# A change to a kernel

A Trainium2 kernel in raw Bass. Each change is traced through the code before it is run; then its result is given, and at the end why.

## The inputs

From the reference program:

~~~python
D_MODEL = 1024
BATCH = 1
SEQ = 512
DEPTH = 2
N_MIXERS = 2
N_POOL_LAYERS = (DEPTH + 1) // 2
N_SSM_LAYERS = DEPTH // 2
RMS_EPS = 1e-5
POOL_WINDOWS = (2, 4, 8, 16)
N_POOL_GROUPS = len(POOL_WINDOWS)
POOL_GROUP = D_MODEL // N_POOL_GROUPS
SSM_EXPAND = 2
D_INNER = SSM_EXPAND * D_MODEL
HEAD_DIM = 64
N_HEADS = D_INNER // HEAD_DIM
N_GROUPS = 4
HEADS_PER_GROUP = N_HEADS // N_GROUPS
D_STATE = 128
CONV_K = 4
CHUNK = 128
CONV_DIM = D_INNER + 2 * N_GROUPS * D_STATE
IN_PROJ_DIM = D_INNER + CONV_DIM + N_HEADS
D_FF = 4 * D_MODEL
kernel_name = "pool_ssd_interleaved_hybrid"
_drawn_inputs = setup_inputs
def setup_inputs(seed: int = 0) -> dict:
    key = jax.random.key(seed)
    ks = jax.random.split(key, 20)
    f32 = jnp.float32
    nrm = lambda k, shape, scale: jax.random.normal(k, shape, f32) * scale
    x = jax.random.normal(ks[0], (BATCH, SEQ, D_MODEL), f32)
    norm_mix_g = 1.0 + nrm(ks[1], (DEPTH, D_MODEL), 0.05)
    norm_mlp_g = 1.0 + nrm(ks[2], (DEPTH, D_MODEL), 0.05)
    pool_w = nrm(ks[3], (N_POOL_LAYERS, N_POOL_GROUPS, POOL_GROUP, POOL_GROUP), POOL_GROUP ** -0.5)
    pool_b = nrm(ks[4], (N_POOL_LAYERS, D_MODEL), 0.02)
    pool_scale = 0.5 + nrm(ks[5], (N_POOL_LAYERS, D_MODEL), 0.05)
    ssm_w_in = nrm(ks[6], (N_SSM_LAYERS, D_MODEL, IN_PROJ_DIM), D_MODEL ** -0.5)
    ssm_conv_w = nrm(ks[7], (N_SSM_LAYERS, CONV_K, CONV_DIM), CONV_K ** -0.5)
    ssm_conv_b = nrm(ks[8], (N_SSM_LAYERS, CONV_DIM), 0.02)
    dt0 = jnp.exp(jax.random.uniform(ks[9], (N_SSM_LAYERS, N_HEADS), f32)
                  * (math.log(0.1) - math.log(0.001)) + math.log(0.001))
    ssm_dt_bias = dt0 + jnp.log(-jnp.expm1(-dt0))
    ssm_a_log = jnp.log(jax.random.uniform(ks[10], (N_SSM_LAYERS, N_HEADS), f32, 1.0, 16.0))
    ssm_d = 1.0 + nrm(ks[11], (N_SSM_LAYERS, N_HEADS), 0.1)
    ssm_norm_g = 1.0 + nrm(ks[12], (N_SSM_LAYERS, D_INNER), 0.05)
    ssm_w_out = nrm(ks[13], (N_SSM_LAYERS, D_INNER, D_MODEL), D_INNER ** -0.5)
    mlp_w1 = nrm(ks[14], (DEPTH, D_MODEL, D_FF), D_MODEL ** -0.5)
    mlp_w2 = nrm(ks[15], (DEPTH, D_FF, D_MODEL), D_FF ** -0.5)
    final_g = 1.0 + nrm(ks[16], (D_MODEL,), 0.05)
    return {"x": x, "norm_mix_g": norm_mix_g, "norm_mlp_g": norm_mlp_g,
            "pool_w": pool_w, "pool_b": pool_b, "pool_scale": pool_scale,
            "ssm_w_in": ssm_w_in, "ssm_conv_w": ssm_conv_w, "ssm_conv_b": ssm_conv_b,
            "ssm_dt_bias": ssm_dt_bias, "ssm_a_log": ssm_a_log, "ssm_d": ssm_d,
            "ssm_norm_g": ssm_norm_g, "ssm_w_out": ssm_w_out,
            "mlp_w1": mlp_w1, "mlp_w2": mlp_w2, "final_g": final_g}
def setup_inputs(seed=0):
    import zlib
    import numpy as np
    out = dict(_drawn_inputs(seed))
    spreads = {}
    factors = {'pool_b': 4.522, 'ssm_conv_b': 3.929}
    for name, (base, spread) in spreads.items():
        noise = np.random.default_rng([zlib.crc32(name.encode()), seed]).standard_normal(out[name].shape)
        drawn = base * np.exp(spread * noise) if base else spread * noise
        out[name] = __import__('jax').numpy.asarray(drawn.astype(out[name].dtype))
    for name, factor in factors.items():
        out[name] = (out[name] * factor).astype(out[name].dtype)
    return out
~~~

## The kernel

This version passes the check below. Parts that the changes do not touch are left out, as marked.

~~~python
from contextlib import ExitStack
import concourse.bass as bass
from concourse import mybir
from concourse.alu_op_type import AluOpType as ALU
F32 = mybir.dt.float32
F32R = mybir.dt.float32r
BF16 = mybir.dt.bfloat16
ACT = mybir.ActivationFunctionType
P = 128
TOK = 512
D_MODEL = 1024
KD = D_MODEL // P
D_FF = 4096
WINDOWS = (2, 4, 8, 16)
REACH = 16
HEADS, HD, GROUPS, CHUNKS, CONV_K = 32, 64, 4, 4, 4
HPG = HEADS // GROUPS
GT = HPG * HD // P
D_INNER = HEADS * HD
CONVS = GT + 2
EPS = 1e-5
N_SOFT = 7
U_POOL = 0
U_MLP0 = 2
BLK = 16
U_SSM = U_MLP0 + 64
U_GROUP = U_SSM + 7
PER_GROUP = GT + CONVS
U_OUT = U_SSM + 1 + 4 * PER_GROUP
U_MLP1 = U_OUT + 16
UNITS = U_MLP1 + 64
A_MLP0 = 2
A_SSM = A_MLP0 + 48
A_OUT = A_SSM + 1 + 4 * PER_GROUP
A_MLP1 = A_OUT + 16
COLS = {}
_at = 0
for _name, _n in (("g0", 8), ("g1", 8), ("g2", 8), ("g3", 8), ("gf", 8), ("pool_b", 8),
                  ("pool_scale", 8), ("conv_w", 96), ("conv_b", 24), ("norm_g", 16), ("skip", 16),
                  ("dt_bias", 32), ("a_log", 32)):
    COLS[_name] = _at
    _at += _n
N_PARAMS = _at
CHUNK_AFTER = {2:0,4:1,6:2,8:3}
CHUNK_AFTER_LAST = {2: 0, 4: 1, 5: 2, 6: 3}
T_GATE, T_SQ, T_NORM = 0, 1, (5, 6)
def tok_after(last):
    return 0
def build(nc, xt, x_tok, pooling, weights, params, consts, out_t):
    ctx = ExitStack()
    with ctx:
        sem = lambda name: ctx.enter_context(nc.semaphore(name))
        at = [nc.sbuf_base + 63 & ~63]
        def sb(name, shape, dtype=F32, offset=None):
            size = 4
            for n in shape[1:]:
                size *= n
            where = at[0] if offset is None else offset
            if offset is None:
                at[0] += size + 31 & ~31
            t = nc.alloc_sbuf_tensor_at(name, shape, dtype, offset=where)
            return t, where
        h, _ = sb("residual", [P, KD, TOK])
        xhi, _ = sb("x_hi", [P, KD, TOK], F32R)
        xhi_f = xhi[:, :, :].bitcast(F32)
        xlo, o_xlo = sb("x_lo", [P, KD, TOK], F32R)
        hg, _ = sb("scaled_residual", [P, KD, TOK], F32, o_xlo)
        act_hi, o_hi = sb("act_hi", [P, BLK, TOK], F32R)
        act_hi_f = act_hi[:, :, :].bitcast(F32)
        act_lo, o_lo = sb("act_lo", [P, BLK, TOK], F32R)
        yx, _ = sb("y_accumulated", [P, BLK, TOK], F32, o_lo)
        zs, _ = sb("z_silu", [P, BLK, TOK], F32, o_hi)
        xact, _ = sb("x_conv", [P, GT, TOK], F32, o_hi + 12 * TOK * 4)
        xn, _ = sb("x_token", [P, CHUNKS, D_MODEL], F32, o_hi)
        junk, _ = sb("x_token_squares", [P, D_MODEL], F32, o_lo)
        pools, _ = sb("pooling_matrices", [P, len(WINDOWS), 2 * (P + REACH)], F32, o_lo + 4 * D_MODEL)
        zeros, _ = sb("zeros", [P, TOK], BF16, o_lo + 4 * D_MODEL + 8 * len(WINDOWS) * (P + REACH))
        raw, _ = sb("w_raw", [P, 2, 1024])
        whi, _ = sb("w_hi", [P, 2, 1024], F32R)
        whi_f = whi[:, :, :].bitcast(F32)
        wlo, _ = sb("w_lo", [P, 2, 1024], F32R)
        prm, _ = sb("params", [P, N_PARAMS])
        cst, _ = sb("constants", [P, 3 * P])
        ones, upper, ident = (cst[:, i * P:(i + 1) * P] for i in range(3))
        r_tok, _ = sb("rstd_token", [P, CHUNKS])
        bias, _ = sb("pool_bias", [P, KD])
        tmp, _ = sb("tmp", [P, 2, TOK])
        sq, o_sq = sb("squares", [P, GT, TOK])
        ssq, _ = sb("square_sum", [P, TOK])
        rstd, _ = sb("rstd", [P, TOK])
        pre, _ = sb("conv_in", [P, CONV_K - 1 + TOK])
        bf, _ = sb("b_feature", [P, TOK])
        cf, _ = sb("c_feature", [P, GROUPS, TOK])
        xdt, _ = sb("x_dt", [P, CHUNKS, TOK])
        bt, _ = sb("b_token", [P, CHUNKS, P])
        cbm, _ = sb("cb_masked", [P, CHUNKS, P])
        dec, _ = sb("x_dt_decayed", [P, 2, TOK])
        mbuf, _ = sb("m", [P, 2, HPG * P])
        e2, _ = sb("decay_in", [P, 2, GT, P])
        state, _ = sb("state", [P, TOK])
        ytmp, _ = sb("y_tmp", [P, TOK])
        rg, _ = sb("group_rstd", [P, TOK])
        hd4 = [P, CHUNKS, HEADS]
        dtx, _ = sb("dt_x", hd4)
        neg_abs, _ = sb("dt_neg_abs", hd4)
        ex, _ = sb("dt_exp", hd4)
        mx, _ = sb("dt_max", hd4)
        rc, _ = sb("dt_rc", hd4)
        ser, _ = sb("dt_series", hd4)
        s2, _ = sb("dt_s2", hd4)
        dt_t, _ = sb("dt_token", hd4)
        adt, _ = sb("a_dt", hd4)
        exp_a, _ = sb("exp_a", [P, HEADS])
        cum, _ = sb("cumulated", [P, 2, CHUNKS * HEADS])
        acs_t = cum[:, 0, :]
        dend, _ = sb("decay_to_end", [P, CHUNKS * HEADS])
        cd, _ = sb("chunk_decay", [P, CHUNKS * HEADS])
        diag = sq[:, GT - 1, :]
        acs_f, _ = sb("a_cs_feature", [HEADS, TOK], F32, o_sq)
        eacs_f, _ = sb("exp_a_cs_feature", [HEADS, TOK], F32, o_sq + TOK * 4)
        assert at[0] <= nc.sbuf_usable_end, (at[0], nc.sbuf_usable_end)
        acs_dram = nc.dram_tensor("acs_scratch", [GROUPS, CHUNKS, HPG, P], F32).ap()
        eacs_dram = nc.dram_tensor("eacs_scratch", [GROUPS, CHUNKS, HPG, P], F32).ap()
        bank = [ctx.enter_context(nc.psum_tensor(f"bank{i}", [P, TOK], F32)) for i in range(8)]
        acc = bank[0:2]
        XT_BANK = (bank[2], bank[4], bank[5], bank[6])
        b_misc, b_yd, b_yo, b_st, b_stat = bank[3], bank[4], bank[5], bank[6], bank[7]
        x_landed = [sem(f"x_landed{m}") for m in range(KD)]
        xtok_landed = [sem(f"x_token_landed{c}") for c in range(CHUNKS)]
        pools_landed = sem("pooling_matrices_landed")
        sum_ready = sem("x_sums_ready")
        tok_mean = sem("x_mean_ready")
        tok_root = sem("x_root_ready")
        xn_ready = sem("x_token_normed")
        zeros_ready = sem("zeros_ready")
        mix_ready = sem("mix_ready")
        bias_ready = sem("pool_bias_ready")
        biased = sem("x_biased")
        biased_pool = sem("x_biased_pool")
        params_landed = sem("params_landed")
        consts_landed = sem("consts_landed")
        raw_landed = [sem("raw_landed0"), sem("raw_landed1")]
        hi_ready = sem("w_hi_ready")
        lo_ready = sem("w_lo_ready")
        wt_used = sem("w_used")
        acc_drained = sem("acc_drained")
        pool_added = sem("pool_added")
        h_done = sem("h_done")
        pooled_hi = sem("pooled_hi_ready")
        pooled_lo = sem("pooled_lo_ready")
        xhi_ready = sem("x_hi_ready")
        xlo_ready = sem("x_lo_ready")
        sq_ready = sem("sq_ready")
        ssq_added = sem("ssq_added")
        stat_ready = sem("stat_ready")
        stat_drained = sem("stat_drained")
        sqrt_done = sem("sqrt_done")
        inverted = sem("token_rstd_ready")
        recip_done = sem("recip_done")
        diag_ready = sem("rstd_diagonal_ready")
        spread_ready = sem("rstd_spread")
        pads_clear = sem("pads_clear")
        chain = sem("dve_chain")
        hid_sq_ready = sem("hidden_square_ready")
        hid_hi_ready = sem("hidden_hi_ready")
        hid_lo_ready = sem("hidden_lo_ready")
        conv_step = sem("conv_step")
        conv_ready = sem("conv_ready")
        silu_done = sem("silu_done")
        skip_ready = sem("skip_ready")
        dtt_ready = sem("dt_transposed")
        dt_na = sem("dt_neg_abs_ready")
        dt_exp = sem("dt_exp_ready")
        adt_ready = sem("adt_ready")
        cum_ready = sem("cum_ready")
        acsf_ready = sem("acs_f_ready")
        dend_in = sem("decay_exponent_ready")
        decays = sem("decays_ready")
        scratch = sem("scratch_written")
        tok_ready = sem("token_major_ready")
        xdt_ready = sem("x_dt_ready")
        cbm_ready = sem("cb_ready")
        bt_ready = sem("b_token_ready")
        dec_ready = sem("dec_ready")
        m_landed = [sem("m_landed0"), sem("m_landed1")]
        e_landed = [sem("e_landed0"), sem("e_landed1")]
        seg_step = sem("segment_step")
        seg_ready = sem("segment_ready")
        exp_done = sem("exp_done")
        m_ready = sem("m_ready")
        yd_ready = sem("y_diag_ready")
        yo_ready = sem("y_off_ready")
        st_ready = sem("state_ready")
        y_step = sem("y_step")
        y_done = sem("y_done")
        h_step = sem("state_step")
        state_ready = sem("state_updated")
        gated = sem("gated")
        yn_ready = sem("y_normed")
        yhi_ready = sem("y_hi_ready")
        ylo_ready = sem("y_lo_ready")
        hg_ready = sem("scaled_ready")
        out_ready = sem("out_ready")
        out_ready_pool = sem("out_ready_pool")
        out_written = sem("out_written")
        def col(name, i, n=1):
            return prm[:, bass.ds(COLS[name] + i, n)]
        prep_from = [None, None, (h_done, 8), (acc_drained, A_OUT + 8), (h_done, 24)]
        gains = ["g0", "g1", "g2", "g3", "gf"]
        sq_base = [None, 0, 8, 32, 40]
        add_base = [None, 1, 10, 31, 40]
        stat_of = [None, 0, 1, 6, 7]
        SSM_SQ, SSM_ADD, SSM_STAT = 16, 18, 2
        block = ctx.enter_context(nc.Block())
        @block.sync
        def _(sp):
            def load_weights(c, r=0):
                if c >= 2:
                    sp.wait_ge(lo_ready, 2 * (c - 1) + 2 * r)
                sp.dma_start(raw[:, c % 2, :], weights[bass.ds(c + r, 1), :, :].rearrange("a p n -> (a p) n")
                             ).then_inc(raw_landed[c % 2], 16)
            def load_acs(g, c):
                sp.dma_start(mbuf[:, c % 2, :],
                             acs_dram[bass.ds(g, 1), c, :, :].rearrange("g h t -> g (h t)")
                             .to_broadcast([P, HPG * P])).then_inc(m_landed[c % 2], 16)
            def load_exp_acs(g, c):
                heads = eacs_dram[bass.ds(g, 1), c, :, :].rearrange("g (i two) t -> g two i t", two=2)
                for half in range(2):
                    sp.dma_start(e2[64 * half:64 * half + 64, c % 2, :, :],
                                 heads[:, half, :, :].to_broadcast([64, GT, P])).then_inc(e_landed[c % 2], 16)
            for c in range(CHUNKS):
                sp.dma_start(xn[:, c, :], x_tok[c, :, :]).then_inc(xtok_landed[c], 16)
            load_weights(0)
            for m in range(KD):
                if m == 2:
                    load_weights(1)
                sp.dma_start(h[:, m, :], xt[m, :, :]).then_inc(x_landed[m], 16)
            sp.dma_start(cst[:, :], consts).then_inc(consts_landed, 16)
            with sp.Fori(0, (U_GROUP - 1) // 2 - 1) as i:
                load_weights(2, 2 * i)
                load_weights(3, 2 * i)
            load_weights(U_GROUP - 1)
            load_weights(U_GROUP)
            sp.wait_ge(acsf_ready, 1)
            sp.wait_ge(decays, 3)
            for g in range(GROUPS):
# ... lines 247 to 295 left out
        def _(act):
            act.dma_start(pools[:, :, :], pooling).then_inc(pools_landed, 16)
            act.dma_start(prm[:, :], params).then_inc(params_landed, 16)
            def round_half(c, half, r=0):
                if isinstance(r, int) and c + r >= UNITS:
                    return
                if half == 0:
                    act.wait_ge(raw_landed[c % 2], 16 * (c // 2 + 1) + 8 * r)
                if c >= 2:
                    act.wait_ge(wt_used, 2 * (c - 2) + half + 1 + 2 * r)
                part = slice(512 * half, 512 * half + 512)
                act.activation(whi[:, c % 2, part], raw[:, c % 2, part], ACT.Copy).then_inc(hi_ready, 1)
            def round_weights(c, r=0):
                round_half(c, 0, r)
                round_half(c, 1, r)
            def square(m, slot):
                act.activation(sq[:, slot, :], h[:, bass.ds(m, 1), :].rearrange("p a t -> p (a t)"),
                               ACT.Square).then_inc(sq_ready, 1)
# ... lines 314 to 326 left out
            def root(k, buf=r_tok):
                act.wait_ge(stat_drained, k + 1)
                act.activation(buf[:, :], buf[:, :], ACT.Sqrt).then_inc(sqrt_done, 1)
# ... lines 330 to 338 left out
            def pooled(m):
                act.wait_ge(mix_ready, m + 1)
                act.activation(xhi[:, m, :], bank[m][:, :], ACT.Copy, scale=col("g0", m)
                               ).then_inc(pooled_hi, 1)
            def add_bias(m):
                act.wait_ge(x_landed[m], 16)
                act.activation(h[:, m, :], h[:, m, :], ACT.Identity, bias=bias[:, m:m + 1]).then_inc(biased, 1)
# ... lines 346 to 378 left out
                    def down(i, r):
                        for e in range(4):
                            round_weights(u0 + 32 * blk + BLK + e + 2, r)
                            if blk == 1 and e % 2:
                                prepare(n_next, 2 * i + e // 2, e // 2, n_next == 4)
# ... lines 384 to 387 left out
            def silu(dst, slot):
                act.activation(dst, tmp[:, slot:slot + 1, :], ACT.Silu).then_inc(silu_done, 1)
            def conv_silu(g, q):
                act.wait_ge(conv_ready, CONVS * g + q + 1)
                dst = (bf[:, :].unsqueeze(1) if q == 0 else cf[:, bass.ds(g, 1), :] if q == 1
                       else xact[:, q - 2:q - 1, :])
                silu(dst, (q + 1) % 2)
                if q >= 2:
                    act.wait_ge(silu_done, PER_GROUP * g + q + 1)
                    act.activation(yx[:, bass.ds(GT * g + q - 2, 1), :], xact[:, q - 2:q - 1, :], ACT.Copy,
                                   scale=col("skip", GT * g + q - 2)).then_inc(skip_ready, 1)
# ... lines 399 to 414 left out
            def exp_segments(g, c):
                act.wait_ge(seg_ready, 4 * g + c + 1)
                act.activation(mbuf[:, c % 2, :], mbuf[:, c % 2, :], ACT.Exp).then_inc(exp_done, 1)
            def group_squares(g):
                act.wait_ge(gated, g + 1)
                for i in range(GT):
                    act.activation(sq[:, i:i + 1, :], yx[:, bass.ds(GT * g + i, 1), :],
                                   ACT.Square).then_inc(sq_ready, 1)
            def group(g, r, first=False, last=False):
                sched = CHUNK_AFTER_LAST if last else CHUNK_AFTER
                for t in range(PER_GROUP + (2 if last else 0)):
# ... lines 426 to 439 left out
                    if t == tok_after(last):
                        act.wait_ge(tok_ready, 6 * g + CHUNKS + 1)
                        act.activation(bt[:, :, :], b_misc[:, :].rearrange("p (c n) -> p c n", c=CHUNKS),
                                       ACT.Copy).then_inc(bt_ready, 1)
                    if not first and t == T_SQ:
                        group_squares(g - 1)
                    if t + 1 in sched:
                        exp_segments(g, sched[t + 1])
                    if not first and t == T_SQ + 2:
                        root(SSM_STAT - 1 + g)
                    if last and t == 9:
# ... lines 451 to 461 left out
        def _(pool):
            pool.memset(pre[:, 0:CONV_K - 1], 0.0).then_inc(pads_clear, 1)
            def split_half(c, half, r=0):
                if isinstance(r, int) and c + r >= UNITS:
                    return
                pool.wait_ge(hi_ready, 2 * c + half + 1 + 2 * r)
                part = slice(512 * half, 512 * half + 512)
                pool.tensor_tensor(wlo[:, c % 2, part], raw[:, c % 2, part], whi_f[:, c % 2, part],
                                   ALU.subtract).then_inc(lo_ready, 1)
            def split_weights(c, r=0):
                split_half(c, 0, r)
                split_half(c, 1, r)
            def clear_sum(n):
                if n > 1:
                    pool.wait_ge(stat_ready, stat_of[n])
                pool.memset(ssq[:, :], 0.0).then_inc(ssq_added, 1)
            def add_squares(n, m, slot):
                pool.wait_ge(sq_ready, sq_base[n] + m + 1)
                pool.wait_ge(ssq_added, add_base[n] + m)
                pool.tensor_tensor(ssq[:, :], ssq[:, :], sq[:, slot, :], ALU.add).then_inc(ssq_added, 1)
# ... lines 482 to 500 left out
                    def down(i, r):
                        for e in range(4):
                            split_weights(u0 + 32 * blk + BLK + e + 2, r)
                            if blk == 1 and e % 2:
                                add_squares(n_next, 2 * i + e // 2, e // 2)
# ... lines 506 to 511 left out
            def decayed(g, c):
                pool.wait_ge(xdt_ready, 4 * g + c + 1)
                if c == 2:
                    pool.wait_ge(st_ready, 3 * g + 1)
                pool.tensor_tensor(
                    dec[:, c % 2, :].rearrange("p (h d) -> p h d", h=HPG),
                    xdt[:, c, :].rearrange("p (h d) -> p h d", h=HPG),
                    dend[:, bass.ds(HEADS * c + HPG * g, HPG)].unsqueeze(2).to_broadcast([P, HPG, HD]),
                    ALU.mult).then_inc(dec_ready, 1)
            def group_sum(g, of=(1, 2, 3)):
                if of[0] == 1:
                    pool.wait_ge(stat_ready, SSM_STAT + g)
                for i in of:
                    pool.wait_ge(sq_ready, SSM_SQ + GT * g + i + 1)
                    if i > 1:
                        pool.wait_ge(ssq_added, SSM_ADD + (GT - 1) * g + i - 1)
                    pool.tensor_tensor(ssq[:, :], sq[:, 0, :] if i == 1 else ssq[:, :], sq[:, i, :],
                                       ALU.add).then_inc(ssq_added, 1)
            def y_residue(g, i):
                pool.wait_ge(yhi_ready, GT * g + i + 1)
                tile = bass.ds(GT * g + i, 1)
                pool.tensor_tensor(act_lo[:, tile, :], yx[:, tile, :], act_hi_f[:, tile, :],
                                   ALU.subtract).then_inc(ylo_ready, 1)
            def group(g, r, first=False, last=False):
                for t in range(PER_GROUP + (2 if last else 0)):
# ... lines 537 to 541 left out
                    if t == 3:
                        decayed(g, 2)
                    if not first and t == T_SQ + 2:
                        group_sum(g - 1, (3,))
                    if not first and t == T_NORM[0] + 1:
                        y_residue(g - 1, 0)
                        y_residue(g - 1, 1)
                    split_half(U_GROUP + 2 + t, 1, r)
                    if not first and t == T_SQ + 1:
                        group_sum(g - 1, (1, 2))
                    if not first and t == T_NORM[1] + 1:
                        y_residue(g - 1, 2)
                        y_residue(g - 1, 3)
# ... lines 555 to 572 left out
        def _(pe):
            def three(out, wh, wl, xh, xl, start, stop):
                pe.matmul(out, wh, xh, start=start, stop=False)
                pe.matmul(out, wh, xl, start=False, stop=False)
                return pe.matmul(out, wl, xh, start=False, stop=stop)
            def unit(c, r, out, hi, lo, tile0, start=True, stop=True, tile_wait=None):
                for k in range(8):
                    if k % 4 == 0:
                        pe.wait_ge(lo_ready, 2 * c + k // 4 + 1 + 2 * r)
                    if tile_wait is not None:
                        tile_wait(k)
                    w = slice(P * k, P * k + P)
                    last = three(out, whi[:, c % 2, w], wlo[:, c % 2, w], hi[:, tile0 + k, :],
                                 lo[:, tile0 + k, :], start and k == 0, stop and k == 7)
                    if k % 4 == 3:
                        last.then_inc(wt_used, 1)
            def accumulator(a, r=0):
                pe.wait_ge(acc_drained, a - 1 + r)
                return acc[a % 2][:, :]
            def statistic(tiles):
                pe.wait_ge(ssq_added, tiles)
                pe.matmul(b_stat[:, :], ones, ssq[:, :], start=True, stop=True).then_inc(stat_ready, 1)
            def statistic_by_token(tiles, others=None):
                pe.wait_ge(ssq_added, tiles)
                for c in range(CHUNKS):
                    last = pe.matmul(b_stat[:, c:c + 1], ssq[:, P * c:P * c + P], ones[:, 0:1],
                                     start=True, stop=True)
                last.then_inc(stat_ready, 1)
            def spread(n):
                pe.wait_ge(diag_ready, CHUNKS * (n + 1))
                pe.matmul(b_stat[:, :], ones, diag[:, :], start=True, stop=True).then_inc(spread_ready, 1)
# ... lines 604 to 617 left out
            def pool_maps(gi):
                pe.wait_ge(lo_ready, gi + 1)
                pe.wait_ge(pooled_lo, 2 * gi + 2)
                for mt in range(2):
                    for k in range(2):
                        w = bass.ds(512 * (gi % 2) + 256 * mt + 128 * k, P)
                        last = three(bank[2 * gi + mt][:, :], whi[:, gi // 2, w], wlo[:, gi // 2, w],
                                     xhi[:, 2 * gi + k, :], xlo[:, 2 * gi + k, :], k == 0, k == 1)
                last.then_inc(wt_used, 1)
# ... lines 627 to 683 left out
            def c_chunk(g, c):
                return cf[:, bass.ds(g, 1), P * c:P * c + P].rearrange("p a t -> p (a t)")
# ... lines 686 to 704 left out
            def group(g, r, first=False, last=False):
                sched = CHUNK_AFTER_LAST if last else CHUNK_AFTER
                for t in range(PER_GROUP + (2 if last else 0)):
# ... lines 708 to 712 left out
                    if t == tok_after(last):
                        token_major(g, first)
                    if not first and t == T_SQ + 2:
                        pe.wait_ge(cbm_ready, g + 1)
                        statistic_by_token(SSM_ADD + (GT - 1) * g)
                    if not first and t == T_SQ + 3:
                        spread(g - 1)
                    if t in sched:
# ... lines 721 to 734 left out
        def _(dve):
            steps = [0]
            def link(ins):
                steps[0] += 1
                ins.then_inc(chain, 1)
                dve.wait_ge(chain, steps[0])
            def residue(n, m):
                dve.wait_ge(xhi_ready, 8 * (n - 1) + m + 1)
                tile = bass.ds(m, 1)
                dve.scalar_tensor_tensor(out=xlo[:, tile, :], in0=h[:, tile, :], scalar=col(gains[n], m),
                                         in1=xhi_f[:, tile, :], op0=ALU.mult, op1=ALU.subtract
                                         ).then_inc(xlo_ready, 1)
            def mean(k, buf, n):
                dve.wait_ge(stat_ready, k + 1)
                dve.tensor_scalar(buf[:, :], b_stat[:, :], 1.0 / n, EPS, ALU.mult, ALU.add
                                  ).then_inc(stat_drained, 1)
            def invert(k, buf, roots):
                if roots is None:
                    dve.wait_ge(stat_drained, k + 1)
                else:
                    dve.wait_ge(sqrt_done, roots)
                dve.reciprocal(buf[:, :], buf[:, :]).then_inc(recip_done, 1)
            def diagonals(k, n, roots):
                dve.wait_ge(stat_ready, k + 1)
                dve.tensor_scalar(r_tok[:, :], b_stat[:, 0:CHUNKS], 1.0 / n, EPS, ALU.mult, ALU.add
                                  ).then_inc(stat_drained, 1)
                dve.wait_ge(sqrt_done, roots)
                dve.reciprocal(r_tok[:, :], r_tok[:, :]).then_inc(inverted, 1)
                dve.wait_ge(inverted, roots - 1)
                for c in range(CHUNKS):
                    dve.tensor_scalar(diag[:, P * c:P * c + P], ident, r_tok[:, c:c + 1], None, ALU.mult
                                      ).then_inc(diag_ready, 1)
# ... lines 767 to 780 left out
            def pooled_residue(m):
                dve.wait_ge(pooled_hi, m + 1)
                dve.scalar_tensor_tensor(out=xlo[:, m, :], in0=bank[m][:, :], scalar=col("g0", m),
                                         in1=xhi_f[:, m, :], op0=ALU.mult, op1=ALU.subtract
                                         ).then_inc(pooled_lo, 1)
            def add_pooled(m):
                dve.wait_ge(wt_used, m // 2 + 1)
                if m < 5:
                    dve.wait_ge(biased, m + 1)
                else:
                    dve.wait_ge(biased_pool, m - 4)
                dve.scalar_tensor_tensor(out=h[:, m, :], in0=bank[m][:, :], scalar=col("pool_scale", m),
                                         in1=h[:, m, :], op0=ALU.mult, op1=ALU.add
                                         ).then_inc(acc_drained if m < 2 else pool_added, 1)
# ... lines 795 to 904 left out
            def by_head(ap):
                return ap.rearrange("p (h d) -> p h d", h=HPG)
            def of_group(t, c, g, n):
                return t[:, bass.ds(HEADS * c + HPG * g, HPG)].unsqueeze(2).to_broadcast([P, HPG, n])
            def y_chunk(g, c):
                return yx[:, bass.ds(GT * g, GT), P * c:P * c + P]
            def tiles(ap):
                return ap.rearrange("p (i t) -> p i t", i=GT)
            def segment(g, c):
                dve.wait_ge(m_landed[c % 2], 16 * (c // 2 + 1) + 32 * g)
                m = by_head(mbuf[:, c % 2, :])
                dve.tensor_tensor(m, m, of_group(acs_t, c, g, P), ALU.subtract).then_inc(seg_step, 1)
                dve.wait_ge(seg_step, 4 * g + c + 1)
                dve.tensor_scalar(m, m, 0.0, None, ALU.min).then_inc(seg_ready, 1)
            def decay_times_cb(g, c):
                dve.wait_ge(exp_done, 4 * g + c + 1)
                dve.wait_ge(cbm_ready, g + 1)
                m = by_head(mbuf[:, c % 2, :])
                dve.tensor_tensor(m, m, cbm[:, c:c + 1, :].to_broadcast([P, HPG, P]), ALU.mult
                                  ).then_inc(m_ready, 1)
# ... lines 925 to 941 left out
            def update_state(g, c):
                dve.wait_ge(st_ready, 3 * g + c + 1)
                if c == 0:
                    dve.tensor_copy(state[:, :], b_st[:, :]).then_inc(state_ready, 1)
                    return
                dve.wait_ge(state_ready, 3 * g + c)
                dve.tensor_tensor(by_head(state[:, :]), by_head(state[:, :]), of_group(cd, c, g, HD), ALU.mult
                                  ).then_inc(h_step, 1)
                dve.wait_ge(h_step, 2 * g + c)
                dve.tensor_tensor(state[:, :], state[:, :], b_st[:, :], ALU.add).then_inc(state_ready, 1)
            def token_major(g):
                for c in range(CHUNKS):
                    dve.wait_ge(tok_ready, 6 * g + c + 1)
                    dve.tensor_tensor(by_head(xdt[:, c, :]), by_head(XT_BANK[c][:, :]),
                                      of_group(dt_t[:, :, :].rearrange("p c h -> p (c h)"), c, g, HD), ALU.mult
                                      ).then_inc(xdt_ready, 1)
                dve.wait_ge(tok_ready, 6 * g + 6)
                dve.tensor_tensor(cbm[:, :, :], b_stat[:, :].rearrange("p (c t) -> p c t", c=CHUNKS),
                                  upper.unsqueeze(1).to_broadcast([P, CHUNKS, P]), ALU.mult).then_inc(cbm_ready, 1)
            def gate(g):
                dve.wait_ge(y_done, 4 * g + 4)
                y = yx[:, bass.ds(GT * g, GT), :]
                dve.tensor_tensor(y, y, zs[:, bass.ds(GT * g, GT), :], ALU.mult).then_inc(gated, 1)
            def take_spread(g):
                dve.wait_ge(spread_ready, g + 1)
                dve.tensor_scalar(rg[:, :], b_stat[:, :], 1.0, None, ALU.mult).then_inc(recip_done, 1)
            def norm_y(g, i):
                dve.wait_ge(recip_done, SSM_STAT + g + 1)
                tile = bass.ds(GT * g + i, 1)
                y = yx[:, tile, :]
                dve.scalar_tensor_tensor(out=y, in0=y, scalar=col("norm_g", GT * g + i),
                                         in1=rg[:, :].unsqueeze(1), op0=ALU.mult, op1=ALU.mult
                                         ).then_inc(yn_ready, 1)
                dve.wait_ge(yn_ready, GT * g + i + 1)
                dve.tensor_scalar(act_hi[:, tile, :], y, 1.0, None, ALU.mult).then_inc(yhi_ready, 1)
            def group(g, r, first=False, last=False):
                sched = CHUNK_AFTER_LAST if last else CHUNK_AFTER
                for t in range(PER_GROUP + (2 if last else 0)):
# ... lines 980 to 991 left out
                    if t == tok_after(last):
                        token_major(g)
                    if not first and t == T_SQ + 2:
                        diagonals(SSM_STAT - 1 + g, D_INNER // GROUPS, 1 + g)
                    if t in sched:
# ... lines 997 to 999 left out
                    if t + 1 in sched:
                        decay_times_cb(g, sched[t + 1])
                    if not first and t == T_SQ + 3:
                        take_spread(g - 1)
                    if not first and t in T_NORM:
                        for i in ((0, 1) if t == T_NORM[0] else (2, 3)):
                            norm_y(g - 1, i)
                    if not first and t == T_GATE:
                        gate(g - 1)
                    if last and t == 7:
# ... lines 1010 to 1015 left out
            def add_output(n):
                a, m = A_OUT + n, n % KD
                dve.wait_ge(wt_used, 2 * (U_OUT + n + 1))
                dve.tensor_tensor(h[:, m, :], h[:, m, :], acc[a % 2][:, :], ALU.add).then_inc(acc_drained, 1)
# ... lines 1020 to 1034 left out
def kernel(**inputs):
# ... lines 1036 to 1039 left out
    def units(w, k_tiles=8):
        k, n = w.shape
        t = w.reshape(k // (P * k_tiles), k_tiles, P, n // P, P)
        return t.transpose(3, 0, 2, 1, 4).reshape(-1, P, k_tiles * P)
    def mlp(i):
        w1, w2 = a["mlp_w1"][i], a["mlp_w2"][i]
        parts = []
        for blk in range(2):
            cols = slice(blk * BLK * P, (blk + 1) * BLK * P)
            parts += [units(w1[:, cols]), units(w2[cols, :])]
        return parts
# ... lines 1051 to 1055 left out
    def conv_cols(g):
        return np.r_[b0 - x0 + g * P:b0 - x0 + (g + 1) * P, c0 - x0 + g * P:c0 - x0 + (g + 1) * P,
                     g * gw:(g + 1) * gw]
# ... lines 1059 to 1067 left out
    def tiles(v):
        return v.reshape(-1, P).T
# ... lines 1070 to 1088 left out
        before = ((l + P - s < w) / w)[:, :REACH]
# ... lines 1090 to 1096 left out
    args = [nc.dram_tensor(k, list(v.shape), F32, kind="ExternalInput").ap() for k, v in arrays.items()]
    out_t = nc.dram_tensor("out_t", [KD, P, TOK], F32, kind="ExternalOutput").ap()
# ... lines 1099 to 1102 left out
~~~

## The check

Each version is built for the chip and then run in the instruction-level simulator with its race detector on. The run must end, and the outputs must be finite and agree with the reference within bounds. A version can fail by a data race, a semaphore race, a deadlock, NaN or inf, wrong values, a read of memory that it has not written, or a refusal by the build. The simulator fills memory that was never written with NaN and refuses most reads of bytes that still belong to an earlier tile.

## Change 1, to the kernel above

~~~diff
--- before.py
+++ after.py
@@ -43,7 +43,7 @@
 N_PARAMS = _at
 CHUNK_AFTER = {2:0,4:1,6:2,8:3}
 CHUNK_AFTER_LAST = {2: 0, 4: 1, 5: 2, 6: 3}
-T_GATE, T_SQ, T_NORM = 0, 1, (5, 6)
+T_GATE, T_SQ, T_NORM = 0, 1, (4, 9)
 def tok_after(last):
     return 0
 def build(nc, xt, x_tok, pooling, weights, params, consts, out_t):
~~~

### Trace

1. The diff has one hunk, one line. `T_GATE, T_SQ, T_NORM = 0, 1, (5, 6)` becomes `(4, 9)`. `T_NORM` appears in two printed loops. VectorE's `group` calls `norm_y` (reads `yx` and `rg`, writes `yx` and `act_hi`, increments `yn_ready` and `yhi_ready`). GpSimd's `group` calls `y_residue` at `T_NORM[0] + 1` and `T_NORM[1] + 1` (waits `yhi_ready`, writes `act_lo`, increments `ylo_ready`). Buffers, banks and shapes keep their sizes.

2. First pair on VectorE, now t = 4. Is `rg` written first? At t = 4 `if not first and t == T_SQ + 3: take_spread(g - 1)` also fires, since T_SQ + 3 = 4, and it stands above the `T_NORM` block. `norm_y(g - 1, 0)` then opens with `dve.wait_ge(recip_done, SSM_STAT + g + 1)` on the previous group. For g = 1 that is 3, and `take_spread` increments `recip_done`. The write of `rg` is therefore complete before its read. This closes.

3. Can the earlier position make a wait cycle? `take_spread` waits `spread_ready`, which PE raises in `spread(g - 1)` at its own t = 4, as before. GpSimd now waits for `yhi_ready` at t = 5, ahead of `split_half(U_GROUP + 2 + t, 1, r)`. VectorE issues the producers at t = 4 after a wait it already had there. The pair keeps its one-step lag; no new cycle appears in the printed lines.

4. Second pair on VectorE, now t = 9. GT = 8*64//128 = 4, CONVS = 6, PER_GROUP = 10. `range(PER_GROUP + (2 if last else 0))` gives t = 0..9 in ordinary groups and 0..11 in the last. So t = 9 exists in every group, and `norm_y(g - 1, 2)` and `(…, 3)` run for g = 1, 2, 3. `rg` must survive until then: for g = 1 and 2 its next writer is `take_spread` of the following group, on the same engine and five steps into that group. `yn_ready` and `yhi_ready` still count in tile order.

5. Aliases for the later write. `act_hi` shares bytes with `zs` and, from tile 12, with `xact`. Tiles written for group g - 1 are 4(g-1)+2 and +3; for g = 3 these are 10 and 11, below 12. `zs` at those tiles was consumed by `gate(g - 1)` at t = 0, and `norm_y` follows through `gated`, the squares, the statistic and the spread. No overlap with `xact`.

6. Second pair on GpSimd: `if not first and t == T_NORM[1] + 1` now needs t = 10. Does t = 10 exist? In ordinary groups t ends at 9. By hand:
   - g = 1, t = 0..9: residues of tiles 0, 1 at t = 5; tiles 2, 3 never.
   - g = 2: tiles 4, 5 at t = 5; tiles 6, 7 never.
   - g = 3 (`last`), t = 0..11: tiles 8, 9 at t = 5; tiles 10, 11 at t = 10.
   Before the change the test was t = 7, which every group reaches. Four `y_residue` calls are lost.

7. What does the loss do? `ylo_ready` is incremented only in `y_residue`. Sixteen tiles (BLK) gave 16 increments if the last group's own four come from the left-out tail; now at most 12. `y_residue` itself waits only `yhi_ready`, with `GT * g + i + 1`.

8. The consumer: PE's `unit` takes a `tile_wait(k)` and reads `lo[:, tile0 + k, :]`; the 16 units of U_OUT cover 2048 rows in two halves of eight tiles for each of eight output tiles. The lines that pass a wait on `ylo_ready` are left out, so its exact threshold is not visible. Any wait protecting the final `act_lo` tile by this counter must ask for 16, a value never reached. PE would then stop, and `add_output`'s `wt_used` wait with it.

9. Could the first half race earlier? `act_lo` tiles 2, 3, 6, 7 would hold normalised `yx`, their last VectorE write. A later residue that fills the count waited on `yhi_ready` past those tiles, so such reads would be ordered, only wrong in content. If no `ylo_ready` wait existed, wrong values would remain; however, the GpSimd to PE dependency needs a semaphore wait, likely on this counter, because engines synchronise only through semaphores, per the Trainium skill's architecture overview.

10. Forecast: the lost t = 10 trips leave `ylo_ready` at 12 of 16 on every schedule. PE waits for the missing count in the output projection and the run never ends. The remaining doubt is the unseen wait; wrong values are the second possibility.

Verdict before the run: it deadlocks (chance of passing: 2 in 100).

### Result

The version read memory that it had not written, or went out of bounds.

~~~text
RuntimeError: Attempt to read data for sbuf tensor act_lo_54 (id: 11) accessed memory that's potentially conflicting with
  - y_accumulated_55 (line 61, 
~~~

## Trying a fix

Step 6 found it: GpSimd's t = 10 never comes in ordinary groups. The refused `act_lo` bytes therefore still belong to `y_accumulated`, placed at `o_lo` on line 61; the message is cut after that. The skipped `y_residue` calls need a reachable step, so GpSimd's test moves and VectorE keeps (4, 9).

~~~diff
--- before.py
+++ after.py
@@ -550,5 +550,5 @@
                     if not first and t == T_SQ + 1:
                         group_sum(g - 1, (1, 2))
-                    if not first and t == T_NORM[1] + 1:
+                    if not first and t == T_NORM[1]:
                         y_residue(g - 1, 2)
                         y_residue(g - 1, 3)
~~~

At t = 9 every non-first group now issues its second pair of residues, so tiles 2, 3, 6, 7, 10 and 11 are written in order and `ylo_ready` regains its four lost increments. GpSimd waits for VectorE's normalisation of the same step, after its own `split_half`, so a cycle looks unlikely. The remaining risk is the left-out tail of the last group, where `rg` or `diag` might be replaced near t = 9. Chance of passing: 86 in 100.

The patched version passed the check.

The run confirms that moving GpSimd's test to t = 9 restores the residues and passes the check; the patched version was not run on a chip. It cures the fault and keeps VectorE's (4, 9). It gives up the one-step lag between the second `norm_y` pair and its residues. A smaller second entry in `T_NORM` would also reach every group, but would take back part of the change. The forecast's risk in the left-out tail did not show.

## Why change 1 failed

The rule that decides comes from the check: the simulator refuses most reads of bytes that still belong to an earlier tile. Before the change, `y_residue` ran at t = 7 in every group after the first and gave those bytes back to `act_lo`.

The refusal came ahead of any endless wait. `ylo_ready` counts tiles without naming them, and `unit` calls `tile_wait(k)` per tile; the lines that set its thresholds are left out, and the message does not name the tile. Likely an early threshold was met by residues of later tiles: 0, 1 and 4 already make three, so PE read tile 2.

The fault is real on a chip too (not run): `three` multiplies `wh` by `xl`, here a full normalised value instead of a small residue. If the left-out waits ask for one more count per tile, PE would later stop, because the counter never reaches 16.

The trace in hindsight. Step 6 found the lost calls correctly, and the totals of 16 and 12 recount. Step 8 stopped too early. "Any wait protecting the final `act_lo` tile by this counter must ask for 16" concerns only the last tile. The step took PE's stop there as the outcome, without asking what the earlier tiles meet. The printed `unit` runs `tile_wait(k)` inside its k loop, just before each product, so counting up from tile 2 would have raised the question whether its threshold can be met by other tiles' increments.

Step 9 came within reach of the answer, saying that tiles 2, 3, 6 and 7 hold normalised `yx`, yet called such reads "ordered, only wrong in content". It did not apply the check's rule on bytes that belong to another tile, although `yx` and `act_lo` are printed at the same offset `o_lo`. Step 10's forecast that PE waits and "the run never ends" was false: the run ended with the refused read. The step ranked wrong values second and omitted this refusal. The patched version passed with only the residue test moved, so the check found no fault in VectorE's steps 4 and 9 themselves.

To carry over. When a schedule constant is moved, check every `t == constant + 1` test against each loop's range. If a producer of some tiles is skipped, follow the first consumer tile upward, since a shared counter can let it through on other tiles' increments.
